# Hybrid transformer layers: attention, gated recurrence, product-key experts, feed-forward, latent attention, state-space

A Trainium2 kernel in Tile, and a series of changes to it. Each change is traced through the code, then its result is given.

The kernel carries 512 tokens through several stages, with the residual held transposed in `xT` as eight `[P, T]` blocks. Weights stream through `wtile`, which gives a high and a low float32r part, and `mm3` accumulates three matmuls per block in PSUM. In the expert stage `V.max`, `V.max_index` and `match_replace` pick 16 key pairs per head and token; `place` turns the pairs of tokens 0 to 383 into dense gate matrices by one-hot matmuls, while the last 128 tokens gather expert rows by indirect DMA. `Norm` collects squares on the Scalar engine, adds them on GpSimd and sums them over partitions with matmuls against `ones`. Tile pools give each tag its slots and order the engines through the tiles that they share.

## The inputs

The reference program's inputs, by name, type and shape:

~~~text
x: float32 [1, 512, 1024]
meta_tokens: float32 [16, 1024]
mix_norm_w: float32 [1, 1024]
w_in: float32 [1, 1024, 3584]
rec_lb_logits: float32 [2, 512]
rec_norm_w: float32 [1, 4, 128]
diff_lambda_q1: float32 [1, 64]
diff_lambda_k1: float32 [1, 64]
diff_lambda_q2: float32 [1, 64]
diff_lambda_k2: float32 [1, 64]
diff_subln_w: float32 [1, 128]
w_out: float32 [1, 1024, 1024]
ffn_norm_w: float32 [1, 1024]
peer_w_query: float32 [1, 1024, 2048]
peer_subkeys: float32 [1, 8, 2, 128, 128]
peer_u: float32 [1, 16384, 1024]
peer_v: float32 [1, 16384, 1024]
final_norm_w: float32 [1024]
c_2: float32 [1, 1024]
positions_2: int32 [1, 512]
w_ada_2: float32 [1, 1024, 9216]
b_ada_2: float32 [1, 9216]
norm_ffn1_2: float32 [1, 1024]
ffn1_w_gate_2: float32 [1, 1024, 2816]
ffn1_w_up_2: float32 [1, 1024, 2816]
ffn1_w_down_2: float32 [1, 2816, 1024]
norm_mix_2: float32 [1, 1024]
w_in_2: float32 [1, 1024, 3248]
conv_w_2: float32 [1, 4, 1536]
conv_b_2: float32 [1, 1536]
dt_bias_2: float32 [1, 16]
a_log_2: float32 [1, 16]
d_skip_2: float32 [1, 16]
ssd_norm_w_2: float32 [1, 1024]
q_norm_w_2: float32 [1, 384]
w_uq_2: float32 [1, 384, 768]
kv_norm_w_2: float32 [1, 256]
w_ukv_2: float32 [1, 256, 1536]
mla_norm_w_2: float32 [1, 1024]
w_out_2: float32 [1, 2048, 1024]
norm_ffn2_2: float32 [1, 1024]
ffn2_w_gate_2: float32 [1, 1024, 2816]
ffn2_w_up_2: float32 [1, 1024, 2816]
ffn2_w_down_2: float32 [1, 2816, 1024]
norm_final_2: float32 [1024]
~~~

## The kernel

This version passes the check below. Parts that the changes do not touch are left out, as marked.

~~~python
import math
from contextlib import ExitStack
import numpy as np
P = 128
T = 512
NM = 16
TE = T + NM
D = 1024
EPS = 1e-6
HW = TE // 2
EB = 4
WT = 3
ADM = 2
MT = 5
EVU = 2
TD = T - P
GB = 3
GB2 = 2
E0 = 2
RW = ((0, 0), (0, 8), (8, 24))
LAG = 2
LAG2 = 3
LA = 3
LE = 4
NEG = -1.0e30
LAM_INIT = 0.8 - 0.6 * math.exp(-0.3 * 0)
D_FF = 2816
MAGIC = 12582912.0
def _two_pi():
    out, rest = [], 2 * math.pi
    for _ in range(6):
        m, e = math.frexp(rest)
        v = math.ldexp(math.floor(m * 16), e - 4)
        out.append(v)
        rest -= v
    return out + [float(np.float32(rest))]
TWO_PI = _two_pi()
COLS = (
# ... lines 39 to 44 left out
COL_AT = {}
# ... lines 46 to 49 left out
NCOLS = _at
def _cols(v, n):
    return np.ascontiguousarray(np.asarray(v, np.float32).reshape(n, P).T)
def _tiles(w):
    k, m = w.shape
    return np.ascontiguousarray(
        w.reshape(k // P, P, m // P, P).transpose(2, 1, 0, 3)).reshape(m // P, P, k)
def _pad(v):
    out = np.zeros((P, v.shape[1]), np.float32)
    out[:v.shape[0]] = v
    return out
def constants():
# ... lines 62 to 67 left out
    c["rope_c"] = np.tile(cos, (4, 1)).astype(np.float32)
# ... lines 69 to 74 left out
    c["iota"] = np.tile(np.arange(P, dtype=np.float32), (P, 1))
    fr = (10000.0 ** (-np.arange(0, 32, 2, dtype=np.float64) / 32)).astype(np.float32)
    c["freq"] = np.stack([np.tile(fr, 8), np.tile(np.repeat(np.float32([-1, 1]), 16), 4)], 1)
# ... lines 78 to 140 left out
def program(tc, A, dbg=None, stop=None):
    import concourse.bass as bass
    from concourse import mybir
    F = mybir.dt.float32
    R = mybir.dt.float32r
    B = mybir.dt.bfloat16
    U8 = mybir.dt.uint8
    U32 = mybir.dt.uint32
    AF = mybir.ActivationFunctionType
    OP = mybir.AluOpType
    AX = mybir.AxisListType
    PSUM = bass.MemoryType.PSUM
    nc = tc.nc
    V, S, G, M = nc.vector, nc.scalar, nc.gpsimd, nc.tensor
    dbg = dbg or {}
    def dump(name, tile, idx=None):
        if name in dbg:
            nc.sync.dma_start(dbg[name] if idx is None else dbg[name][idx], tile)
    root = ExitStack()
    with root:
        const = root.enter_context(tc.tile_pool(name="const", bufs=1))
        wraw = root.enter_context(tc.tile_pool(name="wraw", bufs=3))
        wspl = root.enter_context(tc.tile_pool(name="wspl", bufs=3))
        hp = root.enter_context(tc.tile_pool(name="hres", bufs=1))
        xp = root.enter_context(tc.tile_pool(name="xsplit", bufs=1))
        sm = root.enter_context(tc.tile_pool(name="small", bufs=2))
        def load_const(name, shape, dt=F, eng=nc.sync):
            t = const.tile(shape, F, name=name)
            eng.dma_start(t, A[name])
            return t
        w0 = wraw.tile([P, 1024], F, name="raw")
        nc.sync.dma_start(w0, A["w_in"][0])
        x0T = hp.tile([P, 8, TE], F, name="x0T", tag="X")
# ... lines 174 to 177 left out
        ident = load_const("ident", [P, P], eng=nc.scalar)
        def col(name, i=0):
            a, b = COL_AT[name]
            return cols[:, a + i:a + i + 1]
        identb = const.tile([P, P], B, name="identb")
        V.tensor_copy(identb, ident)
        causal = const.tile([P, P], B, name="causalb")
        ones = const.tile([P, P], F, name="ones")
        V.memset(ones, 1.0)
        half = const.tile([P, 8], F, name="half")
        V.memset(half, -0.5)
        mod = const.tile([P, 72], F, name="mod")
        lastlo = []
        def wtile(src, n=1024, raw=None, pools=None):
            wr, wp = pools or (wraw, wspl)
            if raw is None:
                raw = wr.tile([P, 1024], F, name="raw")
                nc.sync.dma_start(raw[:, :n], src)
            hi = wp.tile([P, 1024], R, name="whi")
            lo = wp.tile([P, 1024], R, name="wlo")
# ... lines 198 to 200 left out
        def mm3(out, w, k, m, xh, xl, first, last):
            hi, lo = w
            a, b = hi[:, k * m:(k + 1) * m], lo[:, k * m:(k + 1) * m]
            M.matmul(out, a, xh, start=first, stop=False, skip_group_check=True)
            M.matmul(out, a, xl, start=False, stop=False, skip_group_check=True)
            M.matmul(out, b, xh, start=False, stop=last, skip_group_check=True)
        def split(hi, lo, src, hi_eng=None, lo_eng=None):
            (hi_eng or S.copy)(hi, src)
            (lo_eng or V).tensor_sub(lo, src, hi.bitcast(F))
        def rstd_of(pst, n, ncol, name):
            ms = sm.tile([P, 8], F, name="ms")
            V.tensor_scalar(ms[:, :ncol], pst, 1.0 / n, EPS, op0=OP.mult, op1=OP.add)
            r = sm.tile([P, 8], F, name="rstd")
            G.tensor_tensor(r[:, :ncol], ms[:, :ncol], half[:, :ncol], op=OP.pow)
            return r
        def spread(out, r, tiles):
            for j, (c, n) in enumerate(tiles):
                M.matmul(out[:, c:c + n], r[:n, j:j + 1].to_broadcast([n, P]), ident[:n, :n],
                         start=True, stop=True)
        nrm = root.enter_context(tc.tile_pool(name="nrm", bufs=1))
        class Norm:
            def __init__(self, nk, pool=nrm, name="nacc", eng=G, acc=None):
                self.nk, self.eng = nk, eng
                self.acc = pool.tile([P, T], F, name=name, bufs=1) if acc is None else acc
                self.k = 0
            def add(self, src, scale=1.0):
                if self.k == 0:
                    S.activation(self.acc, src, AF.Square, scale=scale)
                else:
                    sq = nrm.tile([P, T], F, name="nsq", bufs=2)
                    S.activation(sq, src, AF.Square, scale=scale)
                    self.last = sq
                    if self.k < self.nk - 1:
                        self.eng.tensor_add(self.acc, self.acc, sq)
                self.k += 1
            def mean(self, ps, tag, denom):
                pst = ps.tile([P, 4], F, name="pst", tag=tag)
                stats(pst, self.acc, TT, True, False)
                stats(pst, self.last, TT, False, True)
                return pst
            def rows(self, ps, tag, denom):
                r = rstd_of(self.mean(ps, tag, denom), denom, 4, "n")
                rb = ps.tile([P, T], F, name="nrb", tag=tag)
                spread(rb, r, TT)
                return rb
        def norm_all(src, nk, wcol, ps, tag, tp, sink, n=None):
# ... lines 247 to 251 left out
            for k in range(nk):
                y = tp.tile([P, T], F, name="ny", tag="w")
                V.scalar_tensor_tensor(y, src(k), wcol(k), rb, op0=OP.mult, op1=OP.mult)
                sink(k, y)
        def split_alt(k, hi, lo, y):
            S.copy(hi, y)
            V.tensor_sub(lo, y, hi.bitcast(F))
        TT = [(i * P, P) for i in range(4)]
        TTE = TT + [(T, NM)]
        def stats(pst, sq, tiles, first, last):
            for j, (c, n) in enumerate(tiles):
                M.matmul(pst[:n, j:j + 1], sq[:, c:c + n], ones[:, 0:1], start=first and j == 0,
                         stop=last, skip_group_check=True)
        cact = []
        def load_c(pool, cb=None):
            if cb is None:
                cb = pool.tile([P, D], F, name="cb", bufs=1)
            src = A["c"].to_broadcast([P, D])
            nc.scalar.dma_start(cb, src if len(cb.shape) == 2 else src.rearrange("p (a t) -> p a t", a=2))
            S.activation(cb, cb, AF.Silu)
            cact[:] = [cb]
        def ada(i0, i1, eng=nc.scalar):
            for i in range(i0, i1):
                raw = wraw.tile([P, D], F, name="raw")
                eng.dma_start(raw, A["w_ada"][i])
                rv = raw if len(cact[0].shape) == 2 else raw.rearrange("p (a t) -> p a t", a=2)
                V.scalar_tensor_tensor(rv, rv, 1.0, cact[0], op0=OP.mult, op1=OP.mult,
                                       accum_out=mod[:, i:i + 1])
        with ExitStack() as es:
            cp = es.enter_context(tc.tile_pool(name="b1c", bufs=1))
            rp = es.enter_context(tc.tile_pool(name="b1r", bufs=4))
            hd = es.enter_context(tc.tile_pool(name="b1h", bufs=1))
            tp = es.enter_context(tc.tile_pool(name="b1t", bufs=2))
            ps = es.enter_context(tc.tile_pool(name="b1p", bufs=1, space=PSUM))
            cstage = cp.tile([P, P], F, name="cstage")
            nc.scalar.dma_start(cstage, A["causal"])
            V.tensor_copy(causal, cstage)
            xh = xp.tile([P, 8, TE], R, name="xh")
            xl = xp.tile([P, 8, TE], R, name="xl")
            ahead = [wtile(None, raw=w0), wtile(A["w_in"][1])]
            acc = tp.tile([P, TE], F, name="acc", tag="v1", bufs=1)
            for k in range(8):
# ... lines 294 to 296 left out
                sq = acc if k == 0 else tp.tile([P, TE], F, name="sq", tag="e", bufs=3)
# ... lines 298 to 303 left out
            rbs = cp.tile([P, TE], F, name="rbs")
            def first_norm():
                pst = ps.tile([P, 8], F, name="c", bufs=2)
# ... lines 307 to 311 left out
                rb = ps.tile([P, T], F, name="rb", tag="s", bufs=3)
                spread(rb, r, TT)
                rbm = ps.tile([P, NM], F, name="rbm", tag="s", bufs=3)
# ... lines 315 to 319 left out
            rope_c = cp.tile([P, TE], F, name="rope_c")
            nc.scalar.dma_start(rope_c, A["rope_c"])
            rope_s = cp.tile([P, TE], F, name="rope_s")
            nc.scalar.dma_start(rope_s, A["rope_s"])
            a0, _ = COL_AT["lb"]
            lbt = cp.tile([P, 24], F, name="lbt")
# ... lines 326 to 336 left out
            lam = cp.tile([P, 4], F, name="lam")
            V.tensor_mul(lam[:, 0:2], cols[:, a0:a0 + 2], cols[:, a0 + 2:a0 + 4])
            pl = ps.tile([P, 2], F, name="c", bufs=2)
# ... lines 340 to 345 left out
            mh = hp.tile([P, 8, T], R, name="mh", tag="X")
            ml = cp.tile([P, 8, T], R, name="ml")
            qr = hp.tile([P, 8, T], F, name="qr", tag="Y")
            wi = [0]
            def proj(full):
                w = ahead[wi[0]] if wi[0] < 2 else wtile(A["w_in"][wi[0]])
                wi[0] += 1
                o = ps.tile([P, T], F, name="pj", bufs=3)
# ... lines 354 to 357 left out
                o = (o, ps.tile([P, T], F, name="pj", bufs=3))
# ... lines 359 to 366 left out
            def ev(fn, dst, o):
                for j in range(2):
                    fn(dst[:, j * HW:(j + 1) * HW], o[j][:, :HW])
            def scaled(dst, o):
                for j in range(2):
                    sl = slice(j * HW, (j + 1) * HW)
                    V.tensor_mul(dst[:, sl], o[j][:, :HW], rbs[:, sl])
            def to_nat(name, pool, bufs):
                o = proj(True)
                vt = tp.tile([P, TE], F, name="vt", tag="v", bufs=2)
                scaled(vt, o)
                pn = ps.tile([P, T], F, name="pn", tag="c", bufs=2)
                for j, (c, n) in enumerate(TT):
                    M.transpose(pn[:, c:c + n], vt[:, c:c + n], ident)
                vn = pool.tile([P, 5, P], F, name=name, bufs=bufs)
                S.copy(vn[:, 0:4].rearrange("p a b -> p (a b)"), pn)
                pn = ps.tile([P, P], F, name="pn", tag="c", bufs=2)
# ... lines 384 to 386 left out
            def norm_heads(o, wcol):
                sq = tp.tile([P, T], F, name="sqh", tag="w", bufs=4)
                S.square(sq, o)
                pst = ps.tile([P, 4], F, name="c", bufs=2)
# ... lines 391 to 393 left out
                rb = ps.tile([P, T], F, name="c", bufs=2)
                spread(rb, r, TT)
                y = tp.tile([P, T], F, name="yh", tag="w", bufs=4)
                V.scalar_tensor_tensor(y, o, wcol, rb, op0=OP.mult, op1=OP.mult)
                return y
            def attention(h):
                qT = hd.tile([P, T], F, name="qT", bufs=2)
                kT = hd.tile([P, TE], F, name="kT", bufs=2)
                for t, full in ((qT, False), (kT, True)):
                    o = proj(full)
                    n = TE if full else T
                    x0 = tp.tile([P, TE], F, name="x0", tag="v", bufs=2)
# ... lines 406 to 409 left out
                    x1 = tp.tile([P, TE], F, name="x1", tag="v1", bufs=1)
# ... lines 411 to 418 left out
                os_ = tp.tile([P, T], F, name="os", tag="w", bufs=4)
                for i in range(4):
                    nk = (i + 1) * P
                    pw = []
                    st = sm.tile([P, 12], F, name="sst")
                    for p in range(2):
                        b = p * 64
                        s = ps.tile([P, T], F, name="s", tag="s", bufs=3)
                        q = qT[b:b + 64, i * P:(i + 1) * P]
                        M.matmul(s[:, :nk], q, kT[b:b + 64, :nk], start=True, stop=False, skip_group_check=True)
                        e = tp.tile([P, TE], F, name=f"e{p}", tag="e", bufs=3)
# ... lines 430 to 437 left out
                        else:
                            M.matmul(s[:, nk - P:nk], identb, causal, start=False, stop=True, skip_group_check=True)
                            s2 = ps.tile([P, NM], F, name="s2", tag="s", bufs=3)
# ... lines 441 to 457 left out
                    pt = ps.tile([P, 4 * P], F, name="c", bufs=2)
                    for j in range(i + 1):
                        M.transpose(pt[:, j * P:(j + 1) * P], pw[0][:, j * P:(j + 1) * P], ident)
                    wT = hd.tile([P, T], F, name="wT", bufs=2)
                    S.copy(wT[:, :nk], pt[:, :nk])
                    pm = ps.tile([NM, P], F, name="pmT", tag="c", bufs=2)
                    M.transpose(pm, pw[0][:, nk:n], ident)
                    wTm = hd.tile([NM, P], F, name="wTm", bufs=2)
                    V.tensor_copy(wTm, pm)
                    sl = slice(i * P, nk)
                    o = ps.tile([P, P], F, name="pv", tag="c", bufs=2)
# ... lines 469 to 479 left out
            def rec_proj(h):
# ... lines 481 to 485 left out
                f = rp.tile([P, TE], F, name="f")
# ... lines 487 to 489 left out
                def silu(dst, o):
                    V.tensor_mul(dst, o, rbs[:, :T])
                    sg = tp.tile([P, T], F, name="sg", tag="w", bufs=4)
                    S.activation(sg, dst, AF.Sigmoid)
                    G.tensor_mul(dst, sg, dst)
# ... lines 495 to 499 left out
            def hgrn(h):
                f, q, vn, rg = rec[h]
                kk = hd.tile([P, TE], F, name="kk", bufs=2)
                V.tensor_scalar(kk, f, -1.0, 1.0, op0=OP.mult, op1=OP.add)
                at = hd.tile([P, T], F, name="at")
                at3 = at.rearrange("p (a b) -> p a b", b=P)
                ts = [f]
                for lv in range(8):
                    pa = ps.tile([P, T], F, name="lv", tag="s", bufs=3)
# ... lines 509 to 529 left out
                    t2 = tp.tile([P, nb], F, name=f"t{lv}")
# ... lines 531 to 533 left out
                ax = hd.tile([P, 2 * P], F, name="ax")
                pa = ps.tile([P, T], F, name="lv", tag="s", bufs=3)
# ... lines 536 to 543 left out
                ay = hd.tile([P, 2, 2 * P], F, name="ay")
                pa = ps.tile([P, T], F, name="lv", tag="s", bufs=3)
# ... lines 546 to 549 left out
                t5 = sm.tile([P, 1], F, name="t5")
                V.tensor_mul(t5, t4[:, 0:1], t4[:, 1:2])
                V.tensor_scalar(q[:, 2 * P:], q[:, 2 * P:], t5, None, op0=OP.mult)
                am = hd.tile([NM, T], F, name="am")
                pa = ps.tile([NM, T], F, name="lv", tag="s", bufs=3)
                M.matmul(pa, kk[:, T:TE], q, start=True, stop=True)
                S.copy(am, pa)
                o = ps.tile([P, T], F, name="c", bufs=2)
# ... lines 558 to 565 left out
                os_ = tp.tile([P, T], F, name="os", tag="w", bufs=4)
# ... lines 567 to 572 left out
            for h in range(4):
# ... lines 574 to 576 left out
                if h == 0:
                    lvm = cp.tile([P, 8, P], U8, name="lvm")
                    for i in range(2):
                        cst = tp.tile([P, T], F, name="lvs", tag="w", bufs=4)
# ... lines 581 to 595 left out
            xT = hp.tile([P, 8, T], F, name="xT", tag="Y")
            for m in range(8):
                nc.scalar.dma_start(xT[:, m], xsrc[:, m, :T])
            for m in range(8):
                w = wtile(A["w_out"][m])
                o = ps.tile([P, T], F, name="pj", bufs=3)
                for k in (0, 4, 1, 5, 2, 6, 3, 7):
                    if m == 0 and k == 3:
                        for g in late:
                            next(g, None)
                    mm3(o, w, k, P, mh[:, k], ml[:, k], k == 0, k == 7)
                V.tensor_add(xT[:, m], xT[:, m], o)
                nr.add(xT[:, m])
                dump("h1", xT[:, m], m)
        if stop == 1:
            return
        def res(k):
            return xT[:, k]
        def bias_mod(i0, i1):
            a0, _ = COL_AT["b_ada"]
            V.tensor_add(mod[:, i0:i1], mod[:, i0:i1], cols[:, a0 + i0:a0 + i1])
        dram = root.enter_context(tc.tile_pool(name="dram", bufs=1, space=bass.MemoryType.DRAM))
        NU = 80
        TG = 32
        g_d = dram.tile([P // 4, P, TD // TG, 4 * TG], F, name="g_d")
        e_d = dram.tile([NU, P, TD], F, name="e_d")
        with ExitStack() as es:
            tp = es.enter_context(tc.tile_pool(name="p1t", bufs=5))
            pa = es.enter_context(tc.tile_pool(name="p1a", bufs=2, space=PSUM))
            xh = xp.tile([P, 8, T], R, name="xh")
            xl = xp.tile([P, 8, T], R, name="xl")
            gp = es.enter_context(tc.tile_pool(name="p1g", bufs=1))
            rwp = es.enter_context(tc.tile_pool(name="p1w", bufs=GB))
            qd = ExitStack()
            ps = qd.enter_context(tc.tile_pool(name="p1p", bufs=2, space=PSUM))
            qp = qd.enter_context(tc.tile_pool(name="p1q", bufs=1))
            qs_ = qd.enter_context(tc.tile_pool(name="p1s", bufs=2))
            eg = gp.tile([P, P], mybir.dt.int32, name="eg")
            gg = gp.tile([P, P], F, name="gg")
            hg = gp.tile([P, P], F, name="hg")
            xn = gp.tile([P, D], F, name="xn")
            ya = []
            px = []
            def sink(k, y):
                split_alt(k, xh[:, k], xl[:, k], y)
                if k % 4 == 0:
                    px.append(ps.tile([P, T], F, name="px", tag="d", bufs=3))
                M.transpose(px[-1][:, k % 4 * P:(k % 4 + 1) * P], y[:, TD:], ident)
                if k % 4 == 3:
                    V.tensor_copy(xn[:, k // 4 * T:(k // 4 + 1) * T], px[-1])
                dump("xp", y, k)
            norm_all(res, 8, lambda k: col("ffn_norm", k), ps, "b", tp, sink, nr)
            def gemm8(ps_, src, xh_, xl_, tag, n=T):
                w = wtile(src)
                o = ps_.tile([P, T], F, name="o", tag=tag)
                for k in range(8):
                    mm3(o[:, :n], w, k, P, xh_[:, k, :n], xl_[:, k, :n], k == 0, k == 7)
                return o
            def u_chunk(i):
                o = gemm8(pa, A["peer_u"][i], xh, xl, "a", TD)
                ge = tp.tile([P, TD], F, name="ge", tag="w")
                S.activation(ge, o[:, :TD], AF.Gelu)
                return ge
            done = {}
            EPG = NU // 16
            def early_u():
                if len(done) < NU:
                    j = len(done)
                    i = j // EPG * 8 + (j % EPG) * 8 // EPG + 1
                    done[i] = j
                    nc.sync.dma_start(e_d[j], u_chunk(i))
# ... lines 667 to 670 left out
            def gather(s):
                p = pools[s % len(pools)]
                rw = p.tile([P, D], F, name="rows")
                G.indirect_dma_start(
                    out=rw, out_offset=None, in_=A["u_rows" if s < P else "v_rows"],
                    in_offset=bass.IndirectOffsetOnAxis(ap=eg[:, s % P:s % P + 1], axis=0))
                rows[s] = rw
            def use(s):
# ... lines 679 to 685 left out
                elif s == P:
                    ya.append(hq.tile([P, D], F, name="ya", bufs=1))
# ... lines 688 to 690 left out
            def sparse(want, step):
                want = int(min(want, 2 * P))
                while gat[0] < want or (want == 2 * P and gat[1] < want):
                    if gat[0] - gat[1] > lag[0] or gat[0] == 2 * P:
                        with tc.issue_after(step.ins):
                            use(gat[1])
                        gat[1] += 1
                    if gat[0] < 2 * P:
                        gather(gat[0])
                        gat[0] += 1
            iota = qp.tile([P, P], F, name="iota")
            nc.scalar.dma_start(iota, A["iota"])
            big = hp.tile([P, 4096], F, name="big", tag="X")
# ... lines 704 to 707 left out
            for c in range(16):
                o = gemm8(pa, A["w_query"][c], xh, xl, "a")
                qs = tp.tile([P, T], F, name="qs", tag="w")
                S.copy(qs, o)
                o = ps.tile([P, T], F, name="o2", tag="b")
                for t in range(4):
                    M.matmul(o[:, t * P:(t + 1) * P], qs[:, t * P:(t + 1) * P], sk[:, c], start=True, stop=True)
                sc = tp.tile([P, T], F, name="sc", tag="w")
                S.copy(sc, o)
                for t in range(4):
                    s_ = sc[:, t * P:(t + 1) * P]
                    s2 = qs_.tile([P, P], F, name="s2", tag="cand", bufs=2)
                    V.max(sv[:, t, c, 0:8], s_)
                    V.max_index(si[:, t, c, 0:8], sv[:, t, c, 0:8], s_)
                    V.match_replace(s2, sv[:, t, c, 0:8], s_, NEG)
                    V.max(sv[:, t, c, 8:16], s2)
                    V.max_index(si[:, t, c, 8:16], sv[:, t, c, 8:16], s2)
            slots = {}
            def select(t):
                ts = qs_.tile([P, 8, 16], F, name="ts", tag="ts", bufs=2)
                pos = qs_.tile([P, 8, 16], U32, name="pos", tag="pos", bufs=2)
                for h in range(8):
                    cand = qs_.tile([P, 16, 16], F, name="cand", tag="cand", bufs=2)
                    V.tensor_add(cand, sv[:, t, 2 * h][:, :, None].to_broadcast([P, 16, 16]),
                                 sv[:, t, 2 * h + 1][:, None, :].to_broadcast([P, 16, 16]))
                    cf = cand.rearrange("p a b -> p (a b)")
                    c2 = qs_.tile([P, 256], F, name="c2", tag="cand", bufs=2)
                    V.max(ts[:, h, 0:8], cf)
                    V.max_index(pos[:, h, 0:8], ts[:, h, 0:8], cf)
                    V.match_replace(c2, ts[:, h, 0:8], cf, NEG)
                    V.max(ts[:, h, 8:16], c2)
                    V.max_index(pos[:, h, 8:16], ts[:, h, 8:16], c2)
                    yield
                gt = gg.rearrange("p (a b) -> p a b", b=16) if t == 3 else \
                    qs_.tile([P, 8, 16], F, name="gt", tag="ts", bufs=2)
                V.tensor_sub(gt, ts, ts[:, :, 0:1].to_broadcast([P, 8, 16]))
                S.activation(gt, gt, AF.Exp)
                z = sm.tile([P, 8], F, name="z")
                V.reduce_sum(z, gt, axis=AX.X)
                V.reciprocal(z, z)
                V.tensor_mul(gt, gt, z[:, :, None].to_broadcast([P, 8, 16]))
                nat = []
                for w_ in range(2):
                    ab = qs_.tile([P, P], U32, name="ab", tag="ab", bufs=2)
                    pf = pos.rearrange("p a b -> p (a b)")
                    if w_ == 0:
                        V.tensor_scalar(ab, pf, 4, None, op0=OP.logical_shift_right)
                    else:
                        V.tensor_scalar(ab, pf, 15, None, op0=OP.bitwise_and)
                    af = qs_.tile([P, P], F, name="af", tag="ab", bufs=2)
                    V.tensor_copy(af, ab)
                    sif = qs_.tile([P, 8, 16], F, name="sif", tag="ab", bufs=2)
                    V.tensor_copy(sif, si[:, t, w_::2])
                    idx = qs_.tile([P, P], F, name="idx", tag="idx", bufs=2)
                    for hh in range(4):
                        eq = qs_.tile([P, 2, 16, 16], F, name="eq", tag="ea", bufs=EB)
                        e3 = eq.rearrange("p h a b -> p (h a) b")
                        V.tensor_tensor(e3, af[:, hh * 32:(hh + 1) * 32][:, :, None].to_broadcast([P, 32, 16]),
                                        iota[:, 0:16][:, None, :].to_broadcast([P, 32, 16]), op=OP.is_equal)
                        V.tensor_mul(eq, eq, sif[:, hh * 2:(hh + 1) * 2][:, :, None, :].to_broadcast([P, 2, 16, 16]))
                        V.reduce_sum(idx[:, hh * 32:(hh + 1) * 32], e3, axis=AX.X)
                        yield
                    nat.append(idx)
                if t == 3:
                    V.scalar_tensor_tensor(eg, nat[0], float(P), nat[1], op0=OP.mult, op1=OP.add)
                    yield
                    return
                pT = ps.tile([P, 3 * P], F, name="pT", tag="b")
                for w_ in range(2):
                    M.transpose(pT[:, w_ * P:(w_ + 1) * P], nat[w_], ident)
                M.transpose(pT[:, 2 * P:], gt.rearrange("p a b -> p (a b)"), ident)
                ij = qp.tile([P, 2 * P], F, name="ij", bufs=2)
                gs = qp.tile([P, P], F, name="gs", bufs=2)
                V.tensor_copy(ij, pT[:, 0:2 * P])
                V.tensor_copy(gs, pT[:, 2 * P:])
                slots[t] = (ij, gs)
                yield
            placed = []
            def place(t):
                ij, gs = slots[t]
                for g in range(t * P, (t + 1) * P, TG):
                    stg = qp.tile([P, P, TG], F, name="stg", bufs=2)
                    for n0 in range(g, g + TG, 4):
                        o = ps.tile([P, 4, P], F, name="pg", tag="d", bufs=3)
                        c = n0 - t * P
                        sh = [P, 4, P]
                        io = iota[:, None, :].to_broadcast(sh)
                        ea = qs_.tile(sh, F, name="ea", tag="ea", bufs=EB)
                        V.tensor_tensor(ea, io, ij[:, c:c + 4][:, :, None].to_broadcast(sh), op=OP.is_equal)
                        eb = qs_.tile(sh, F, name="eb", bufs=EB)
                        placed[:] = [V.tensor_tensor(eb, io, ij[:, P + c:P + c + 4][:, :, None].to_broadcast(sh), op=OP.is_equal)]
                        ag = qs_.tile(sh, F, name="ag", bufs=EB)
                        for n in range(4):
                            S.activation(ag[:, n], ea[:, n], AF.Copy, scale=gs[:, c + n:c + n + 1])
                            M.matmul(o[:, n], eb[:, n], ag[:, n], start=True, stop=True)
                        S.copy(stg[:, :, n0 - g:n0 - g + 4], o.rearrange("p t i -> p i t"))
                        yield
# ... lines 805 to 811 left out
            def rest():
                for t in (3, 1, 2):
                    yield from select(t)
# ... lines 815 to 827 left out
            hq = es.enter_context(tc.tile_pool(name="p1h", bufs=2))
            vw = (es.enter_context(tc.tile_pool(name="p1vr", bufs=3)),
                  es.enter_context(tc.tile_pool(name="p1vs", bufs=3)))
            vd = ExitStack()
            pv = vd.enter_context(tc.tile_pool(name="p1v", bufs=1, space=PSUM))
            rw2 = es.enter_context(tc.tile_pool(name="p1w2", bufs=GB2))
            n0 = NU - len(done)
            for _ in range(n0):
                early_u()
                sparse(gat[0] + 1, lastlo[0])
            wsq = gp.tile([P, 8, 2], F, name="wsq")
            fw = cols[:, COL_AT["fin_norm"][0]:COL_AT["fin_norm"][1]]
            V.memset(wsq[:, :, 0], 1.0)
            V.tensor_mul(wsq[:, :, 1], fw, fw)
            sp = gat[0]
            pools = [rwp] * GB + [rw2] * GB2
            lag[0] = LAG2
            gts = hp.tile([P, 2, TD // TG, 4, TG], F, name="gts", tag="X")
            acc = [pv.tile([P, T], F, name=f"acc{j}") for j in range(6)]
            hid, gated = {}, []
            cost = np.cumsum([4.1 if i in done else 8.3 for i in range(P)])
            def hidden(i):
                if i % 4 == 0:
# ... lines 851 to 855 left out
                hh_ = hq.tile([P, TD], R, name="hh", bufs=LA + 2)
                hl_ = hq.tile([P, TD], R, name="hl", bufs=LA + 2)
# ... lines 858 to 860 left out
            def reload(i):
                if i in done:
                    spilled[i] = hq.tile([P, TD], F, name="ges", bufs=4)
                    nc.sync.dma_start(spilled[i], e_d[done[i]])
# ... lines 865 to 884 left out
            ys = [rwp.tile([P, D], F, name="rows") for t in range(3)]
            for t in range(3):
                for j in range(2):
                    (V.tensor_copy if j else S.copy)(ys[t][:, j * T:(j + 1) * T], acc[t * 2 + j])
            ys += ya
            vd.close()
            ps = es.enter_context(tc.tile_pool(name="p1e", bufs=3, space=PSUM))
            pst = ps.tile([P, 4, 2], F, name="pst", bufs=1)
            def sums(m, sq):
                for t in range(4):
                    M.matmul(pst[:, t], sq[:, t * P:(t + 1) * P], wsq[:, m], start=m == 0 and t == 0,
                             stop=m == 7, skip_group_check=True)
            prev = None
            for m in range(8):
                o = ps.tile([P, T], F, name="yT", tag="b")
                for t in (3, 0, 1, 2):
                    M.transpose(o[:, t * P:(t + 1) * P], ys[t][:, m * P:(m + 1) * P], ident)
                V.tensor_add(res(m), res(m), o)
                sq = tp.tile([P, T], F, name="sqe", tag="w")
                S.square(sq, res(m))
                if prev:
                    sums(*prev)
                prev = m, sq
                dump("h2", res(m), m)
            sums(*prev)
            r1 = rstd_of(pst[:, :, 0], D, 4, "n")
            q = sm.tile([P, 8], F, name="q12")
            V.tensor_mul(q[:, 0:4], r1[:, 0:4], r1[:, 0:4])
            V.tensor_mul(q[:, 0:4], q[:, 0:4], pst[:, :, 1])
            r2 = rstd_of(q[:, 0:4], D, 4, "n")
            V.tensor_mul(q[:, 4:8], r1[:, 0:4], r2[:, 0:4])
        bias_mod(0, 24)
        if stop == 2:
            return
        mcol = lambda j, k: mod[:, j * 8 + k:j * 8 + k + 1]
        def mod_norm(wname, j, tp, ps, name, nr, final=None):
            xh = xp.tile([P, 8, T], R, name="xh")
            xl = xp.tile([P, 8, T], R, name="xl")
            w1 = sm.tile([P, 8], F, name="w1")
            a0, a1 = COL_AT[wname]
            V.scalar_tensor_tensor(w1, mod[:, (j + 1) * 8:(j + 2) * 8], 1.0, cols[:, a0:a1],
                                   op0=OP.add, op1=OP.mult)
            if final is None:
                rb = nr.rows(ps, "c", D)
            else:
                a0, a1 = COL_AT["fin_norm"]
                V.tensor_mul(w1, w1, cols[:, a0:a1])
                r1, q = final
                rb = ps.tile([P, T], F, name="nrb", tag="c", bufs=2)
                spread(rb, q[:, 4:8], TT)
            for k in range(8):
                y = tp.tile([P, T], F, name="ny", tag="w")
                V.scalar_tensor_tensor(y, res(k), w1[:, k:k + 1], rb, op0=OP.mult, op1=OP.mult)
                if k % 2 == 0 and name not in dbg:
                    S.activation(xh[:, k], y, AF.Identity, bias=mcol(j, k))
                    V.scalar_tensor_tensor(xl[:, k], y, mcol(j, k), xh[:, k].bitcast(F),
                                           op0=OP.add, op1=OP.subtract)
                else:
                    S.activation(y, y, AF.Identity, bias=mcol(j, k))
                    S.copy(xh[:, k], y)
                    G.tensor_sub(xl[:, k], y, xh[:, k].bitcast(F))
                    dump(name, y, k)
            if final is not None:
                rb = ps.tile([P, T], F, name="nrb", tag="c", bufs=2)
                spread(rb, r1, TT)
                for k in range(8):
                    V.scalar_tensor_tensor(res(k), res(k), col("fin_norm", k), rb, op0=OP.mult, op1=OP.mult)
                    dump("x2", res(k), k)
            return xh, xl
        def ffn(n, j, tp, ps, fp, xh, xl, name, done=None):
            fh = fp.tile([P, 22, T], R, name="fh")
            fa = hp.tile([P, 8, T], R, name="fa", tag="X")
            fb = fp.tile([P, 14, T], R, name="fb")
            fl = lambda i: fa[:, i] if i < 8 else fb[:, i - 8]
            for i in range(22):
                og = gemm8(ps, A[f"ffn{n}gate"][i], xh, xl, "a")
                ou = gemm8(ps, A[f"ffn{n}up"][i], xh, xl, "b")
                t = tp.tile([P, T], F, name="sg", tag="w")
                S.activation(t, og, AF.Silu)
                V.tensor_mul(t, t, ou)
                split(fh[:, i], fl(i), t)
                if n == 1 and i > 1:
                    ada(24 + (48 - 8 * ADM) * (i - 2) // 20, 24 + (48 - 8 * ADM) * (i - 1) // 20)
            nr = None if done else Norm(8)
            gc = sm.tile([P, 8], F, name="gc")
            V.tensor_scalar(gc, mod[:, (j + 2) * 8:(j + 3) * 8], 0.5, None, op0=OP.mult)
            for m in range(8):
                o = ps.tile([P, T], F, name="o", tag="a")
                for kg, kn in ((0, 8), (8, 8), (16, 6)):
                    w = wtile(A[f"ffn{n}down"][m, :, kg * P:(kg + kn) * P], kn * P)
                    if n == 1:
                        if kg // 8 < ADM:
                            ada(72 - 8 * ADM + m * ADM + kg // 8, 73 - 8 * ADM + m * ADM + kg // 8)
                    for k in range(kn):
                        mm3(o, w, k, P, fh[:, kg + k], fl(kg + k), kg + k == 0, kg + k == 21)
                V.scalar_tensor_tensor(res(m), o, gc[:, m:m + 1], res(m), op0=OP.mult, op1=OP.add)
                if done is None:
                    nr.add(res(m))
                else:
                    done(m)
                dump(name, res(m), m)
            if n == 1:
                bias_mod(24, 72)
            return nr
        with ExitStack() as es:
            tp = es.enter_context(tc.tile_pool(name="f1t", bufs=6))
            fp = es.enter_context(tc.tile_pool(name="f1w", bufs=1))
            ps = es.enter_context(tc.tile_pool(name="f1p", bufs=2, space=PSUM))
            xh, xl = mod_norm("n_ffn1", 0, tp, ps, "hf1", None, (r1, q))
            load_c(fp)
            nr = ffn(1, 0, tp, ps, fp, xh, xl, "x3")
        if stop == 3:
            return
        with ExitStack() as es:
            tp = es.enter_context(tc.tile_pool(name="mxt", bufs=MT))
            mp = es.enter_context(tc.tile_pool(name="mxp", bufs=1))
            ps = es.enter_context(tc.tile_pool(name="mxq", bufs=2, space=PSUM))
            xh, xl = mod_norm("n_mix", 3, tp, ps, "hm", nr)
            def w2(i, tag="a"):
                return gemm8(ps, A["w_in2"][i], xh, xl, tag)
            nr3 = Norm(8, mp, "nacc2")
            def out_half(half_, mh, ml, nr=None, pool=None):
                for m in range(8):
                    o = ps.tile([P, T], F, name="o", tag="a")
# ... lines 1009 to 1011 left out
                    if nr:
                        if m == 0:
                            rp_ = ps.tile([P, T], F, name="nrb", tag="c", bufs=2)
                            spread(rp_, rstd_of(nr.mean(ps, "c", D), D, 4, "n"), TT)
                            rb = pool.tile([P, T], F, name="rb", tag="wT", bufs=WT)
                            S.copy(rb, rp_)
                        t = tp.tile([P, T], F, name="ot", tag="w")
# ... lines 1019 to 1025 left out
            xsT = mp.tile([P, 8, T], F, name="xsT")
            bc = mp.tile([P, 4, T], F, name="bc")
            H = 16
            for i in range(12):
                o = w2(i, "a")
                dst = xsT[:, i] if i < 8 else bc[:, i - 8]
                xpad = tp.tile([P, T + 4], F, name="xpad", tag="w")
# ... lines 1033 to 1039 left out
            def steps(xd, small):
# ... lines 1041 to 1056 left out
                na = sm.tile([H, 1], F, name="na")
# ... lines 1058 to 1065 left out
                acs = mp.tile([48, T], R, name="acs")
                V.tensor_scalar(acs, ones[:48, 0:1].to_broadcast([48, T]), 0.0, None, op0=OP.mult)
                split(acs[0:H], acs[32:32 + H], ac, V.tensor_copy)
                pt = ps.tile([P, T], F, name="pt", tag="c", bufs=2)
# ... lines 1070 to 1072 left out
                dn_ = mp.tile([P, 128], F, name="dtn")
                V.tensor_copy(dn_, pt[:, :128])
                return acs, dn_
            with ExitStack() as el:
                lp = el.enter_context(tc.tile_pool(name="mla", bufs=1))
                fr = lp.tile([P, 2], F, name="fr")
                nc.scalar.dma_start(fr, A["freq"])
                posi = tp.tile([P, T], mybir.dt.int32, name="posi", tag="w")
                nc.scalar.dma_start(posi, A["pos"].to_broadcast([P, T]))
                ang = tp.tile([P, T], F, name="ang", tag="w")
# ... lines 1083 to 1085 left out
                for shift in (0.25, 0.0):
                    t = lp.tile([P, T], F, name="trig", tag="wT", bufs=WT)
                    kq = tp.tile([P, T], F, name="kq", tag="w")
# ... lines 1089 to 1100 left out
                qhl = lp.tile([P, 6, T], R, name="qhl")
                vhl = lp.tile([P, 4, T], R, name="vhl")
                qh, ql, vh, vl = qhl[:, 0:3], qhl[:, 3:6], vhl[:, 0:2], vhl[:, 2:4]
                def eight(tag, name, dt=F):
                    return lp.tile([P, T], dt, name=name, tag=tag, bufs=8)
                def rope(raw, sw, dsts):
                    t1 = tp.tile([P, T], F, name="t1", tag="w")
                    V.tensor_mul(t1, raw, cosr)
                    t2 = tp.tile([P, T], F, name="t2", tag="w")
                    V.tensor_mul(t2, sw, sinr)
                    for at, dst in dsts:
                        V.tensor_add(dst, t1[at:at + 32], t2[at:at + 32])
                def lora(i0, n, wname, th, tl):
# ... lines 1114 to 1122 left out
                    rb = ps.tile([P, T], F, name="nrb", tag="c", bufs=2)
                    spread(rb, r, TT)
                    for k in range(n):
                        y = tp.tile([P, T], F, name="ny", tag="w")
# ... lines 1127 to 1135 left out
                t1 = tp.tile([P, T], F, name="t1", tag="w")
                V.tensor_mul(t1[64:96], o[64:96], cosr[64:96])
                t2 = tp.tile([P, T], F, name="t2", tag="w")
# ... lines 1139 to 1144 left out
                def up(name, i, n, th, tl, tag):
                    w = wtile(A[name][i], n * P)
                    o = ps.tile([P, T], F, name="o", tag=tag)
                    for k in range(n):
                        mm3(o, w, k, P, th[:, k], tl[:, k], k == 0, k == n - 1)
                    return o
# ... lines 1151 to 1161 left out
                vn = hp.tile([P, 4, D], F, name="vn", tag="X")
                wv = [wtile(A["w_uv"][k]) for k in range(2)]
                for t in range(4):
                    sl = slice(t * P, (t + 1) * P)
                    for hf in range(2):
                        cs = slice(hf * 512, (hf + 1) * 512)
                        o = ps.tile([P, T], F, name="o", tag="a")
# ... lines 1169 to 1183 left out
                for h in range(8):
                    o = ps.tile([P, T], F, name="o", tag="d")
                    for i in range(4):
                        nk = (i + 1) * P
                        sl = slice(i * P, nk)
                        wT = lp.tile([P, T], F, name="wT", tag="wT", bufs=WT)
                        s = ps.tile([P, T], F, name="s", tag="ab"[i % 2])
# ... lines 1191 to 1193 left out
                        st = sm.tile([P, 4], F, name="st4")
                        V.reduce_max(st[:, 0:1], s[:, :nk], axis=AX.X)
                        V.tensor_scalar(st[:, 1:2], st[:, 0:1], -sc, None, op0=OP.mult)
                        e = tp.tile([P, T], F, name="e", tag="w")
# ... lines 1198 to 1200 left out
                        pt = ps.tile([P, T], F, name="pt", tag="c", bufs=2)
# ... lines 1202 to 1214 left out
            with ExitStack() as el:
                lp = el.enter_context(tc.tile_pool(name="ssd", bufs=1))
                ctb = lp.tile([P, P], B, name="ctb")
                cst = tp.tile([P, P], F, name="cst", tag="w")
# ... lines 1219 to 1222 left out
                pl = ps.tile([P, 64], F, name="pl", tag="c", bufs=2)
                M.matmul(pl, ident[:, P - 1:P].to_broadcast([P, P]), acn, start=True, stop=True)
                nega = lp.tile([P, 64], F, name="nega")
                V.tensor_scalar(nega, acn, -1.0, None, op0=OP.mult)
                dec = lp.tile([P, 4, H], F, name="dec")
# ... lines 1228 to 1230 left out
                cd = lp.tile([P, 4, H], F, name="cd")
                S.activation(cd.rearrange("p c h -> p (c h)"), pl, AF.Exp)
                bn = lp.tile([P, 4, 256], F, name="bn", tag="bs")
                cbT = lp.tile([P, 2, T], F, name="cbT")
                for g in range(2):
                    pt = ps.tile([P, T], F, name="pt", tag="c", bufs=2)
                    pc = ps.tile([P, T], F, name="pc", tag="d")
# ... lines 1238 to 1243 left out
                xdt = lp.tile([P, 4, D], F, name="xdt")
                prev = [None]
                for c in range(4):
                    sl = slice(c * P, (c + 1) * P)
                    for hf in range(2):
                        pt = ps.tile([P, T], F, name="pt", tag="c", bufs=2)
# ... lines 1250 to 1256 left out
                    xe = wraw.tile([P, D], F, name="raw")
# ... lines 1258 to 1260 left out
                    pv = lp.tile([P, D], F, name=f"prev{c}")
                    for g in range(2):
                        gs = slice(g * 512, (g + 1) * 512)
                        o = ps.tile([P, T], F, name="o", tag="d")
# ... lines 1265 to 1273 left out
                sel1 = lp.tile([48, H], R, name="sel1")
                V.tensor_add(sel1, ident[:48, :H], ident[:48, 32:32 + H])
                sel = lp.tile([48, H, 64], R, name="sel", tag="bs")
                V.tensor_copy(sel, sel1.bitcast(F)[:, :, None].to_broadcast([48, H, 64]))
                mh = hp.tile([P, 8, T], R, name="mh", tag="X")
                ml = lp.tile([P, 8, T], R, name="ml")
                for m in range(8):
                    g = m // 4
                    py = ps.tile([P, T], F, name="py", tag="d")
                    for u in range(2):
                        r_ = 2 * m + u
                        pa = ps.tile([P, T], F, name="pa", tag="b")
# ... lines 1286 to 1290 left out
                        L = tp.tile([P, T], F, name="L", tag="w")
# ... lines 1292 to 1299 left out
                    pe = ps.tile([P, T], F, name="pe", tag="b")
                    M.matmul(pe, sel[:, 2 * m:2 * m + 2].rearrange("p h d -> p (h d)"), acs,
                             start=True, stop=True)
                    E = tp.tile([P, T], F, name="E", tag="w")
                    S.activation(E, pe, AF.Exp)
                    po = ps.tile([P, T], F, name="po", tag="c", bufs=2)
# ... lines 1306 to 1313 left out
                    sz = tp.tile([P, T], F, name="sz", tag="w")
# ... lines 1315 to 1320 left out
                        def sink(k, y, g=g):
                            split(mh[:, 4 * g + k], ml[:, 4 * g + k], y)
                            dump("ymix", y, 4 * g + k)
# ... lines 1324 to 1328 left out
        with ExitStack() as es:
            tp = es.enter_context(tc.tile_pool(name="f2t", bufs=4))
            ps = es.enter_context(tc.tile_pool(name="f2p", bufs=2, space=PSUM))
            op = es.enter_context(tc.tile_pool(name="outp", bufs=1))
            ot = op.tile([P, 4, D], F, name="ot")
            nr = Norm(8)
            def done(m):
                nr.add(res(m))
                y = tp.tile([P, T], F, name="yo", tag="w")
                V.tensor_scalar(y, res(m), col("n_fin", m), None, op0=OP.mult)
                pt = ps.tile([P, 4, P], F, name="pt", tag="d")
                for t in range(4):
                    M.transpose(pt[:, t], y[:, t * P:(t + 1) * P], ident)
                S.copy(ot[:, :, m * P:(m + 1) * P], pt)
            fp = es.enter_context(tc.tile_pool(name="f2w", bufs=1))
# ... lines 1344 to 1353 left out
def kernel(**inputs):
# ... lines 1355 to 1360 left out
    A = {n: nc.dram_tensor(n, v.shape, mybir.dt.from_np(v.dtype), kind="ExternalInput").ap()
         for n, v in arrays.items()}
    A["out"] = nc.dram_tensor("out", (T, D), mybir.dt.float32, kind="ExternalOutput").ap()
# ... lines 1364 to 1368 left out
~~~

## The check

Each version is built for the chip and then run in the instruction-level simulator with its race detector on. The run must end, and the outputs must be finite and agree with the reference within bounds. A version can fail by a data race (a PSUM bank conflict among them), a semaphore race, a deadlock, NaN or inf, wrong values, a read of memory that it has not written, or a refusal by the build. The simulator fills memory that was never written with NaN and refuses most reads of bytes that still belong to an earlier tile. Tile gives a tile its slot at its first write; tiles of one tag take their slots in the order in which the code first writes them, while other ready work may be reordered; a deadlock over slots is found when the kernel is built.

## Change 1, to the kernel above

~~~diff
--- before.py
+++ after.py
@@ -716,7 +716,7 @@
                 S.copy(sc, o)
                 for t in range(4):
                     s_ = sc[:, t * P:(t + 1) * P]
-                    s2 = qs_.tile([P, P], F, name="s2", tag="cand", bufs=2)
+                    s2 = qs_.tile([P, P], F, name="s2", tag="s2", bufs=2)
                     V.max(sv[:, t, c, 0:8], s_)
                     V.max_index(si[:, t, c, 0:8], sv[:, t, c, 0:8], s_)
                     V.match_replace(s2, sv[:, t, c, 0:8], s_, NEG)
@@ -747,20 +747,32 @@
                 V.reciprocal(z, z)
                 V.tensor_mul(gt, gt, z[:, :, None].to_broadcast([P, 8, 16]))
                 nat = []
-                for w_ in range(2):
+                pf = pos.rearrange("p a b -> p (a b)")
+                pn = qs_.tile([P, P], F, name="pn", bufs=1)
+                V.tensor_copy(pn, pf)
+                rank = [qs_.tile([P, P], F, name=f"rank{w_}", bufs=1) for w_ in range(2)]
+                ra, rb = rank
+                V.tensor_scalar(ra, pn, -48.0, 0.0, op0=OP.add, op1=OP.max)
+                for sh, off in ((3, -1.0), (2, -6.0)):
                     ab = qs_.tile([P, P], U32, name="ab", tag="ab", bufs=2)
-                    pf = pos.rearrange("p a b -> p (a b)")
-                    if w_ == 0:
-                        V.tensor_scalar(ab, pf, 4, None, op0=OP.logical_shift_right)
-                    else:
-                        V.tensor_scalar(ab, pf, 15, None, op0=OP.bitwise_and)
+                    V.tensor_scalar(ab, pf, sh, None, op0=OP.logical_shift_right)
                     af = qs_.tile([P, P], F, name="af", tag="ab", bufs=2)
                     V.tensor_copy(af, ab)
+                    V.scalar_tensor_tensor(ra, af, off, ra, op0=OP.add, op1=OP.max)
+                V.tensor_scalar(rb, ra, 8.0, 8.0, op0=OP.mult, op1=OP.add)
+                V.scalar_tensor_tensor(rb, ra, 16.0, rb, op0=OP.mult, op1=OP.min)
+                af = qs_.tile([P, P], F, name="af", tag="ab", bufs=2)
+                V.tensor_scalar(af, ra, 4.0, 24.0, op0=OP.mult, op1=OP.add)
+                V.tensor_tensor(rb, rb, af, op=OP.min)
+                V.scalar_tensor_tensor(rb, ra, 48.0, rb, op0=OP.add, op1=OP.min)
+                V.tensor_sub(rb, pn, rb)
+                for w_ in range(2):
+                    af = rank[w_]
                     sif = qs_.tile([P, 8, 16], F, name="sif", tag="ab", bufs=2)
                     V.tensor_copy(sif, si[:, t, w_::2])
                     idx = qs_.tile([P, P], F, name="idx", tag="idx", bufs=2)
                     for hh in range(4):
-                        eq = qs_.tile([P, 2, 16, 16], F, name="eq", tag="ea", bufs=EB)
+                        eq = qs_.tile([P, 2, 16, 16], F, name="eq", bufs=2)
                         e3 = eq.rearrange("p h a b -> p (h a) b")
                         V.tensor_tensor(e3, af[:, hh * 32:(hh + 1) * 32][:, :, None].to_broadcast([P, 32, 16]),
                                         iota[:, 0:16][:, None, :].to_broadcast([P, 32, 16]), op=OP.is_equal)
@@ -792,13 +804,12 @@
                         c = n0 - t * P
                         sh = [P, 4, P]
                         io = iota[:, None, :].to_broadcast(sh)
-                        ea = qs_.tile(sh, F, name="ea", tag="ea", bufs=EB)
-                        V.tensor_tensor(ea, io, ij[:, c:c + 4][:, :, None].to_broadcast(sh), op=OP.is_equal)
                         eb = qs_.tile(sh, F, name="eb", bufs=EB)
                         placed[:] = [V.tensor_tensor(eb, io, ij[:, P + c:P + c + 4][:, :, None].to_broadcast(sh), op=OP.is_equal)]
                         ag = qs_.tile(sh, F, name="ag", bufs=EB)
                         for n in range(4):
-                            S.activation(ag[:, n], ea[:, n], AF.Copy, scale=gs[:, c + n:c + n + 1])
+                            V.tensor_scalar(ag[:, n], iota, ij[:, c + n:c + n + 1], gs[:, c + n:c + n + 1],
+                                            op0=OP.is_equal, op1=OP.mult)
                             M.matmul(o[:, n], eb[:, n], ag[:, n], start=True, stop=True)
                         S.copy(stg[:, :, n0 - g:n0 - g + 4], o.rearrange("p t i -> p i t"))
                         yield
~~~

The change rewrites how `select` turns `pos` into the two operands held in `rank`, gives `s2` and `eq` their own slots, and builds `ag` with one `V.tensor_scalar` instead of `ea` and an activation. Two things are to be checked: whether the arithmetic filling `rank` inverts the order in which `cand` lays out its pairs, and whether `ag[:, n]` holds `gs` where `iota` equals `ij` and zero elsewhere.

`cand` is a `[P, 16, 16]` tile flattened row by row, so `pos` is 16a + b for pair (a, b). The new code sets `ra` to the largest of 0, pos − 48, (pos >> 3) − 1 and (pos >> 2) − 6. Pair (1, 0) lies at 16 and gives 1. Pair (2, 0) lies at 32, where the last two terms are 3 and 2, so `ra` is 3; `rb` subtracts min(48, 32, 36, 51) = 32 and becomes 0. Pair (2, 0) is read as (3, 0). Pair (3, 0), at 48, gives 6 and is read as (6, 0). The arithmetic inverts the layout only for row 0 and the first eight columns of row 1.

`ag[:, n]` is `iota` compared with one column of `ij`, which yields 1.0 or 0.0, times `gs`. That is the former scaled one-hot row, so this place holds.

Its `ij`, however, comes from `idx`, which looks up `sif` at the wrong rank, while `gt` keeps the true pair's weight. `eg` inherits the same error for `t == 3`. Tokens receive the wrong experts, and the output is wrong.

Verdict: it gives wrong values.

Result: the version gave wrong values.

~~~text
output 0 (1, 512, 1024): relative error 2.493e-01 (under 2e-2 is asked for); farthest at (0, 254, 592): -2.7803409099578857 for 0.9396863579750061
~~~

## Change 2, to the kernel above

~~~diff
--- before.py
+++ after.py
@@ -716,7 +716,7 @@
                 S.copy(sc, o)
                 for t in range(4):
                     s_ = sc[:, t * P:(t + 1) * P]
-                    s2 = qs_.tile([P, P], F, name="s2", tag="cand", bufs=2)
+                    s2 = qs_.tile([P, P], F, name="s2", tag="s2", bufs=2)
                     V.max(sv[:, t, c, 0:8], s_)
                     V.max_index(si[:, t, c, 0:8], sv[:, t, c, 0:8], s_)
                     V.match_replace(s2, sv[:, t, c, 0:8], s_, NEG)
@@ -760,7 +760,7 @@
                     V.tensor_copy(sif, si[:, t, w_::2])
                     idx = qs_.tile([P, P], F, name="idx", tag="idx", bufs=2)
                     for hh in range(4):
-                        eq = qs_.tile([P, 2, 16, 16], F, name="eq", tag="ea", bufs=EB)
+                        eq = qs_.tile([P, 2, 16, 16], F, name="eq", bufs=2)
                         e3 = eq.rearrange("p h a b -> p (h a) b")
                         V.tensor_tensor(e3, af[:, hh * 32:(hh + 1) * 32][:, :, None].to_broadcast([P, 32, 16]),
                                         iota[:, 0:16][:, None, :].to_broadcast([P, 32, 16]), op=OP.is_equal)
@@ -792,13 +792,12 @@
                         c = n0 - t * P
                         sh = [P, 4, P]
                         io = iota[:, None, :].to_broadcast(sh)
-                        ea = qs_.tile(sh, F, name="ea", tag="ea", bufs=EB)
-                        V.tensor_tensor(ea, io, ij[:, c:c + 4][:, :, None].to_broadcast(sh), op=OP.is_equal)
                         eb = qs_.tile(sh, F, name="eb", bufs=EB)
                         placed[:] = [V.tensor_tensor(eb, io, ij[:, P + c:P + c + 4][:, :, None].to_broadcast(sh), op=OP.is_equal)]
                         ag = qs_.tile(sh, F, name="ag", bufs=EB)
                         for n in range(4):
-                            S.activation(ag[:, n], ea[:, n], AF.Copy, scale=gs[:, c + n:c + n + 1])
+                            V.tensor_scalar(ag[:, n], iota, ij[:, c + n:c + n + 1], gs[:, c + n:c + n + 1],
+                                            op0=OP.is_equal, op1=OP.mult)
                             M.matmul(o[:, n], eb[:, n], ag[:, n], start=True, stop=True)
                         S.copy(stg[:, :, n0 - g:n0 - g + 4], o.rearrange("p t i -> p i t"))
                         yield
~~~

The change gives `s2` and `eq` their own slots in `qs_`, drops `ea`, and builds each `ag[:, n]` with one `V.tensor_scalar` that compares `iota` and multiplies by `gs`. Two things are to be checked: whether `ag[:, n]` equals the former one-hot row scaled by `gs`, and whether the slots of `s2`, `cand` and `eq` are freed in an order that lets `select` and `place` interleave.

`V.tensor_scalar` compares `iota` with `ij[:, c + n:c + n + 1]`, one value per partition, and multiplies the 1.0 or 0.0 by `gs[:, c + n:c + n + 1]`. The old `ea[:, n]` was the same comparison and the activation scaled it by the same column, so every element is equal. Both scalars are F tiles, which meets the rule of the Trainium skill, "VectorE: DVE Perf Modes", that two `[P, 1]` scalars share a dtype.

`s2` is written by `match_replace` and last read by the following `V.max_index`. `cand` and `c2` alternate over two slots, and `c2` is last read before the head's `yield`; `eq` is last read by `V.reduce_sum` before its `yield`. All of these are Vector instructions that read nothing `place` writes, so no slot of the three tags needs an instruction of `place` to free it.

In `place`, a new `ag` needs the matmuls of the tile four steps back. Those wait for `eb` and `ag` tiles already written and for an `o` slot that an earlier copy out of PSUM frees. `eb`, with the same `EB` slots, already made the Vector engine wait for the same matmuls before the change, so no new circle forms. Space shrinks as well: the `ea` tag's four 2 KiB slots become two for `eq`, and `s2` adds two of 512 bytes.

Verdict: it passes the check.

Result: the version passed the check.

## Change 3, on top of change 2

~~~diff
--- before.py
+++ after.py
@@ -726,12 +726,15 @@
             def select(t):
                 ts = qs_.tile([P, 8, 16], F, name="ts", tag="ts", bufs=2)
                 pos = qs_.tile([P, 8, 16], U32, name="pos", tag="pos", bufs=2)
+                s1, s2 = sv[:, t, 0::2], sv[:, t, 1::2]
+                cd = qs_.tile([P, 8, 64], F, name="cd", bufs=1)
+                for at, a0, na, nb in ((0, 0, 1, 16), (16, 1, 3, 8), (40, 4, 4, 4), (56, 8, 8, 1)):
+                    V.tensor_add(cd[:, :, at:at + na * nb].rearrange("p h (a b) -> p h a b", b=nb),
+                                 s1[:, :, a0:a0 + na][:, :, :, None].to_broadcast([P, 8, na, nb]),
+                                 s2[:, :, 0:nb][:, :, None, :].to_broadcast([P, 8, na, nb]))
                 for h in range(8):
-                    cand = qs_.tile([P, 16, 16], F, name="cand", tag="cand", bufs=2)
-                    V.tensor_add(cand, sv[:, t, 2 * h][:, :, None].to_broadcast([P, 16, 16]),
-                                 sv[:, t, 2 * h + 1][:, None, :].to_broadcast([P, 16, 16]))
-                    cf = cand.rearrange("p a b -> p (a b)")
-                    c2 = qs_.tile([P, 256], F, name="c2", tag="cand", bufs=2)
+                    cf = cd[:, h]
+                    c2 = qs_.tile([P, 64], F, name="c2", tag="s2", bufs=2)
                     V.max(ts[:, h, 0:8], cf)
                     V.max_index(pos[:, h, 0:8], ts[:, h, 0:8], cf)
                     V.match_replace(c2, ts[:, h, 0:8], cf, NEG)
~~~

The change replaces the 256 pair sums in `cand` with 64 sums per head in `cd`, written in four blocks, and lets `c2` share the tag of `s2`. Two things are to be checked: whether the four blocks of `cd` include every pair that can rank among the top 16, and whether the shift and mask applied to `pos` recover the row and column of each `cd` position.

The blocks of `cd` are row 0 with 16 columns, rows 1 to 3 with 8, rows 4 to 7 with 4, and rows 8 to 15 with 1: 16 + 24 + 16 + 8 = 64 sums. Both score lists are sorted, so pair (a, b) is preceded by every pair with smaller or equal indices, and it can rank among 16 only if (a + 1)(b + 1) is at most 16. Row 0 needs 16 columns, row 1 needs 8, row 2 needs 5, row 3 and row 4 need 4 and 3, rows 5 to 7 need 2, and rows 8 to 15 need 1. The blocks include all of them, so the values in `ts` are right.

`V.max_index` now returns a position in the 64-element row, yet `ab` is still `pf` shifted right by 4 and `pf` masked with 15. Positions 0 to 23 decode correctly. Pair (2, 0) lies at 24 and decodes to row 1, column 8; pair (3, 0) lies at 32 and decodes to (2, 0); pair (8, 0), at 56, decodes to (3, 8).

`idx` then looks up `sif` at those ranks, so `eg` and `ij` name other experts while `gt` carries the true pairs' weights. The output is wrong.

Verdict: it gives wrong values.

Result: the version gave wrong values.

~~~text
output 0 (1, 512, 1024): relative error 1.570e-01 (under 2e-2 is asked for); farthest at (0, 435, 592): 4.160576343536377 for 0.534326434135437
~~~
